# A change to a kernel

A Trainium2 kernel in raw Bass. Each change is traced through the code before it is run; then its result is given, and at the end why.

## The inputs

From the reference program:

~~~python
D_MODEL = 1024
BATCH = 1
SEQ = 512
DEPTH = 1
MIX_DIM = D_MODEL
RWKV_HEADS = 8
RWKV_HEAD_DIM = 64
RWKV_DIM = RWKV_HEADS * RWKV_HEAD_DIM
LORA_W = 64
LORA_A = 64
LORA_G = 128
DIFF_HEADS = 4
DIFF_HEAD_DIM = 64
DIFF_DIM = DIFF_HEADS * 2 * DIFF_HEAD_DIM
RWKV_COLS = 3 * RWKV_DIM + LORA_W + LORA_A + LORA_G
DIFF_COLS = 3 * DIFF_DIM
IN_COLS = RWKV_COLS + DIFF_COLS
Q_BLOCK = 128
D_FF = 2816
CONV_WIDTH = 3
DECAY_SCALE = math.exp(-0.5)
RWKV_LN_EPS = 64e-5
NORM_EPS = 1e-6
SUBLN_EPS = 1e-5
NEG_INF = -1e30
D_CONV = D_MODEL // 2
D_POOL = D_MODEL // 2
D_SC = D_MODEL // 2
CONV_A_K = 31
SC_K = 3
POOL_WINDOWS = (2, 4, 8, 16)
N_POOL_GROUPS = len(POOL_WINDOWS)
POOL_GROUP_DIM = D_POOL // N_POOL_GROUPS
POOL_OUT_DIM = D_MODEL // N_POOL_GROUPS
MAX_WINDOW = max(POOL_WINDOWS)
N_BRANCH = 3
PROJ_SPLITS = (D_CONV, 2 * D_CONV, 2 * D_CONV + D_POOL, 2 * D_CONV + D_POOL + D_SC,
               2 * D_CONV + D_POOL + 2 * D_SC, 2 * D_CONV + D_POOL + 3 * D_SC)
def setup_inputs(seed=0):
    out = dict(first_inputs(seed))
    for name, value in second_inputs(seed + 1).items():
        if name != "x":
            out[name + "_2"] = value
    return out
def setup_inputs(seed=0):
    import zlib
    import numpy as np
    out = dict(_drawn_inputs(seed))
    spreads = {}
    factors = {'k_k': 6.963,
     'ln_x_b': 4.177,
     'lambda_q1': 5.401,
     'conv_b': 2.723,
     'norm_mix_g_2': 3.634,
     'conv_a_b_2': 21.926,
     'ln_a_g_2': 34.076,
     'ln_a_b_2': 30.727,
     'pool_scale_2': 7.391,
     'norm_x_g_2': 8.0,
     'norm_mem_g_2': 8.0,
     'norm_ffn_g_2': 4.288,
     'b_rg_2': 29.867,
     'b_re_2': 49.485,
     'norm_f_g_2': 7.901}
    for name, (base, spread) in spreads.items():
        noise = np.random.default_rng([zlib.crc32(name.encode()), seed]).standard_normal(out[name].shape)
        drawn = base * np.exp(spread * noise) if base else spread * noise
        out[name] = __import__('jax').numpy.asarray(drawn.astype(out[name].dtype))
    for name, factor in factors.items():
        out[name] = (out[name] * factor).astype(out[name].dtype)
    return out
~~~

## The kernel

This version passes the check below. Parts that the changes do not touch are left out, as marked.

~~~python
import math
from contextlib import ExitStack
import concourse.bass as bass
from concourse import mybir
F32 = mybir.dt.float32
F32R = mybir.dt.float32r
ALU = mybir.AluOpType
ACT = mybir.ActivationFunctionType
AX = mybir.AxisListType
P = 128
D = 1024
S = 512
KT = D // P
TT = S // P
# ... lines 15 to 20 stand in the diff
LAM_INIT = 0.8 - 0.6 * math.exp(-0.3 * 0)
CONV_A = 31
TAPS = 11
POOL_PAD = 16
RING = 4
BLK = KT * 2 * P
STAGES = [("in", 13, 26, 14), ("out", 4, 8, 0), ("ffn", 34, 68, 68), ("mix", 12, 24, 24), ("gate", 16, 40, 24),
          ("o", 4, 8, 8), ("kv", 8, 16, 0), ("q", 4, 8, 0), ("xo", 4, 8, 8), ("moe", 48, 96, 96)]
B0, T0, E0, TILES_TO = {}, {}, {}, []
_b = _t = _e = 0
# ... lines 31 to 54 left out
CCOLS = [("ident", P), ("ones", P), ("blk", P), ("eps", 8), ("alibi", S), ("mask_nr", 2 * HD), ("mask_lv", LEVELS * HD),
         ("reset", S), ("spare", S), ("id64", HD), ("invcnt", 4 * POOL_PAD), ("rank", 4),
         ("upto", P), ("count", P), ("token", 2 * TT), ("base", 16)]
BEATS = ["nr", "ak", "l1", "l2", "l3", "l4", "l5", "x", "wu", "gh", "s2", "s3", "y1", "s4", "s5", "s6", "s7",
         "y", "mu", "var"]
# ... lines 60 to 64 left out
    at, out = 0, {}
# ... lines 66 to 71 left out
def build(nc, xT, memT, wstream, params, consts, lora, poolw, normf, out):
    with ExitStack() as ctx:
# ... lines 74 to 76 left out
        KB = 1024
        def at(name, shape, offset, dt=F32):
            assert offset + 4 * math.prod(shape) <= nc.sbuf_usable_end, name
            return nc.alloc_sbuf_tensor_at(name, [P, *shape], dt, offset=offset)
# ... lines 81 to 114 left out
        V = at("V", [4, S], ar + 16 * KB)
# ... lines 116 to 124 left out
        ring = top_of["raw"] + 16 * KB
        AT = at("AT", [TT, S], ring + 40 * KB)
        Wt = [at("Wr", [8, S], top_of["raw"]), at("Wx", [8, S], x_off)]
        AR = at("AR", [TT, 2, P], x_off + 16 * KB)
        BT = at("BT", [S], x_off + 20 * KB)
        KH = at("KH", [S], x_off + 22 * KB)
        BON = at("BON", [S], x_off + 24 * KB)
        AXb = at("AXb", [TT, 2, 2, HD], x_off + 28 * KB)
        Btok = at("Btok", [TT, P], ring)
        Ktok = at("Ktok", [TT, P], ring + 2 * KB)
        Vtok = at("Vtok", [TT, P], ring + 4 * KB)
        Z = at("Z", [TT, P], ring + 6 * KB)
# ... lines 137 to 144 stand in the diff
        STt = [at(f"ST{i}", [NCH, HD], wo[i] + 8 * KB) for i in range(2)]
        HSt = [at(f"HS{i}", [NCH, HD], wo[i] + 14 * KB) for i in range(2)]
        Fo = at("Fo", [KT, S], ar + 32 * KB)
        HH = at("HH", [KT, S], ar, F32R)
        HL = at("HL", [KT, S], ar + 16 * KB, F32R)
        gl = at("gl", [2, S], ar + 48 * KB)
        yv = at("yv", [2, S], ar + 52 * KB)
        cpar = at("cpar", [64], ar + 56 * KB)
        gateg = at("gateg", [4, TT, 4], ar + 56 * KB + 256)
        gcur = at("gcur", [TT, 4], ar + 56 * KB + 512)
# ... lines 155 to 170 left out
        XTK = at("XTK", [TT, D], ar)
        XSL = at("XSL", [4, D], ar + 16 * KB)
        YG = [at("YG0", [TT, 2, S], ar + 16 * KB), at("YG1", [TT, 2, S], x_off)]
# ... lines 174 to 197 left out
        CA = at("CA", [4, S], ar + 32 * KB)
# ... lines 199 to 213 left out
        acc = ctx.enter_context(nc.psum_tensor("acc", [P, 4, S], F32))
        mb = ctx.enter_context(nc.psum_tensor("mb", [P, 4, S], F32))
        def cs(name, a=0, b=None):
            o, w = CO[name]
            return cst[:, o + a:o + (w if b is None else b)]
# ... lines 219 to 221 left out
        ident, ones, blk = cs("ident"), cs("ones"), cs("blk")
# ... lines 223 to 232 left out
        names = ("lam_dot lora_act at_sc at_mx at_e at_p at_t at_te at_o at_sq at_ss at_sd at_done rk_up rk_upg "
                 "rk_sig rk_g rk_kk rk_cum rk_ksq rk_kss rk_kmx rk_ksd rk_exp rk_hat rk_bsum rk_bonus rk_tok "
                 "rk_toke rk_nr rk_ak rk_q rk_qm rk_t rk_tm rk_tt rk_tte rk_x rk_xe rk_wu rk_wue rk_z rk_zs rk_gh "
                 "rk_gs rk_hs rk_s rk_st rk_y rk_ys rk_y1 rk_mu rk_d rk_dsq rk_var op_n op_hi la_rr la_sp rk_sd "
                 "rk_vr rk_vs rk_kr rk_ks at_rr at_sp rk_done mixed act_done gate_raw hid_ready acc_added ch_ready la_in "
# ... lines 238 to 242 left out
        def in_beats(main, side, pairs=4):
            for ct in range(pairs):
                for beat in BEATS:
                    if beat in main:
                        main[beat](ct)
                    for name in SIDE.get(beat, ()):
                        if name in side:
                            side[name](ct + 1)
                        elif name[:-1] in side and name[-1].isdigit():
                            side[name[:-1]](TT * ct + int(name[-1]))
                        elif "head_" + name in side:
# ... lines 254 to 268 left out
        def bank(hh, x):
            return (mb if hh else acc)[:, x if hh else 2 + x, :]
        def rows_bank(g, e=1):
            return acc[:, 0, :] if g == 3 else mb[:, 1 if g else e % 2, :]
        def turn_bank(hh):
            return acc[:, 1 - hh, 0:TT * HD]
        def hp(c):
            return slice(HD * c, HD * c + HD)
# ... lines 277 to 369 left out
        def _(pe):
# ... lines 371 to 375 left out
            def keep_busy(dst, n):
                for _ in range(n):
                    mm(dst[:, 0:P], ident, ones, start=True, stop=True)
# ... lines 379 to 383 left out
            def block_tiles(n, t, slot, bank, xs=(XH, XL), kt=KT, ns=S, need=None):
                begin_block(n, t)
                for k in range(kt):
                    if need is not None:
                        pe.wait_ge(need[0], need[1] + k)
                    for j in range(2):
                        last = mm3(acc[:, (bank + j) % 4, 0:ns], (wh[:, slot, k, j, :], wl[:, slot, k, j, :]),
# ... lines 391 to 412 left out
            def norm_spread(r, nt=TT):
                pe.wait_ge(rs_ready, NARROW[r])
                for t in range(nt):
                    last = mm(mb[:, 1, t * P:(t + 1) * P], rs[:, t:t + 1].to_broadcast([P, P]), ident,
# ... lines 417 to 424 left out
            def raw_blocks(name, r):
                for b in range(2):
                    n, t = B0[name] + b, T0[name] + 2 * b
                    begin_block(n, t)
                    for k in range(KT):
# ... lines 430 to 440 left out
                        elif b == 0 and k == KT - 1:
# ... lines 442 to 448 left out
            def pair_spread(dst, src):
                for t in range(TT):
                    for hh in range(2):
                        last = mm(dst[HD * hh:HD * hh + HD, t * P:(t + 1) * P],
                                  src[:, t, hh:hh + 1].to_broadcast([P, HD]), ident, start=True, stop=True)
                return last
            def keys(ct):
                if ct < 4:
                    pe.wait_ge(s["rk_ksq"], ct + 1)
                    pair_sums(mb[:, 1, 8:16], Wt[ct % 2][:, 5, :]).then_inc(s["rk_kss"], 1)
            def key_spread(ct):
                if ct < 4:
                    pe.wait_ge(s["rk_kr"], ct + 1)
                    pair_spread(bank(1, 1), kn).then_inc(s["rk_ks"], 1)
# ... lines 463 to 465 left out
            keys(0)
            for b in (11, 12):
                token_tiles(B0["in"] + b, T0["in"] + 2 * b, (XH, XL), ((0, 1), (2, 3)))
                if b == 11:
                    key_spread(0)
# ... lines 471 to 483 left out
            def turn(u):
                pe.wait_ge(s["at_p"], u + 1 + (u % TT == 0))
                for j in range(u % TT + 1):
                    last = nc.tensor.transpose(turned_of(u)[:, j * P:(j + 1) * P], SC[:, u % 2, 0, j * P:(j + 1) * P], ident)
                last.then_inc(s["at_t"], 1)
                if u == 4 * TT - 1:
                    keep_busy(acc[:, 2, :], 4)
# ... lines 491 to 501 left out
            def head_spread(h):
                pe.wait_ge(s["at_rr"], h + 1)
                for t in range(TT):
                    last = mm(mb[:, 2, t * P:(t + 1) * P], hn[:, t:t + 1].to_broadcast([P, P]), ident,
                              start=True, stop=True)
                last.then_inc(s["at_sp"], 1)
            def up(ct):
# ... lines 509 to 513 left out
                elif ct == 4:
# ... lines 515 to 518 left out
                mm(bank(0, 1), lor[0:64, 0, c], LO[0:64, :], start=True, stop=True)
                mm(bank(1, 1), lor[64:128, 0, c], LO[64:128, :], start=True, stop=True).then_inc(s["rk_up"], 1)
            def up_gate(ct):
                if ct < 4:
                    pe.wait_ge(s["rk_sig"], ct + 1)
                    mm(bank(0, 1), lor[:, 1, ct * P:(ct + 1) * P], GLO[:, :], start=True,
                       stop=True).then_inc(s["rk_upg"], 1)
            def var_spread(ct):
                pe.wait_ge(s["rk_vr"], ct + 1)
                pair_spread(mb[:, 1, :], vn).then_inc(s["rk_vs"], 1)
            def turned_in(ct, i, a):
                if i:
                    pe.wait_ge(s["rk_toke"], 4 * ct + i)
                for t in range(TT):
                    last = nc.tensor.transpose(acc[:, 3, t * P:(t + 1) * P], a(t), ident)
                last.then_inc(s["rk_tok"], 1)
            def bonus(ct):
                pe.wait_ge(s["rk_toke"], 4 * ct + 4)
                mm(acc[:, 3, :], blk, Wt[ct % 2][:, 3, :], start=True, stop=True).then_inc(s["rk_bsum"], 1)
            def products(hh, x, left):
                ps = hp(hh)
                for t in range(TT):
                    for c in range(2):
                        o = t * P + HD * c
                        last = mm(bank(hh, x)[hp(c), t * P:(t + 1) * P].rearrange("p (a j) -> p a j", a=2),
                                  left[ps, o:o + HD], AR[ps, t, :, hp(c)], start=True, stop=True)
# ... lines 545 to 560 stand in the diff
                if ct:
                    mu(ct - 1)
                else:
                    pe.wait_ge(s["rk_g"], 1)
                pe.wait_ge(s["rk_hat"], 3 * ct + 2)
                for hh in range(2):
                    if hh and ct:
                        pe.wait_ge(s["rk_d"], ct)
                    products(hh, 1, KH).then_inc(s["rk_ak"], 1)
            def by_halves(out_, left, right):
                for t in range(TT):
                    for c in range(2):
                        last = mm(out_[hp(c), t * HD:(t + 1) * HD], left(hp(c), t), right(hp(c), t),
# ... lines 574 to 618 stand in the diff
                pe.wait_ge(s["rk_kmx"], min(ct + 2, 4))
                for hh in range(2):
                    by_halves(mb[:, 1, hh * TT * HD:(hh + 1) * TT * HD], lambda p, t: AKRK[p, hh, t, 0, :],
# ... lines 622 to 628 stand in the diff
                            last = mm(bank(hh, 0)[hp(c), t * P:(t + 1) * P], TTm[hp(c), hh, t, :],
                                      AXb[hp(c), t, hh].rearrange("p a b -> p (a b)"), start=True, stop=True)
                    last.then_inc(s["rk_wu"], 1)
            def gh(ct):
                for hh in range(2):
                    ps = hp(hh)
                    pe.wait_ge(s["rk_wue"], 2 * ct + hh + 1)
                    for c in range(NCH):
                        t, cp = c // 2, hp(c % 2)
                        g, h = slice(t * HD, (t + 1) * HD), slice(256 + t * HD, 256 + (t + 1) * HD)
                        mm(acc[ps, c % 2, g], WU[cp, hh, t, 0:HD], Btok[cp, t, ps], start=True, stop=True)
                        mm(acc[ps, c % 2, h], Btok[cp, t, ps], WU[cp, hh, t, HD:P], start=True, stop=False)
                        last = mm(acc[ps, c % 2, h], Ktok[cp, t, ps], Vtok[cp, t, ps], start=False, stop=True)
# ... lines 642 to 644 left out
                for c in range(2):
                    for t in range(TT):
                        for hh in range(2):
                            last = mm(bank(c, 1)[hp(hh), t * HD:(t + 1) * HD], WU[hp(c), hh, t, 0:HD],
                                      NR[hp(c), hh, t, 1, :], start=True, stop=True)
                    last.then_inc(s["rk_z"], 1)
            def y1(ct):
                for t in range(TT):
                    for c in range(2):
                        for hh in range(2):
                            o = acc[hp(hh), c, t * HD:(t + 1) * HD]
                            mm(o, WU[hp(c), hh, t, HD:P], NR[hp(c), hh, t, 1, :], start=True, stop=False)
                            last = mm(o, Vtok[hp(c), t, hp(hh)], AKRK[hp(c), hh, t, 1, :], start=False,
                                      stop=True)
                last.then_inc(s["rk_y1"], 1)
            def enter(c):
                def run(ct):
# ... lines 662 to 664 left out
                    for hh in range(2):
                        ps = slice(HD * hh, HD * hh + HD)
                        last = mm(mb[ps, 0, 0:HD], GTt[ct % 2][ps, c - 1, :], STt[ct % 2][ps, c - 1, :],
# ... lines 668 to 680 left out
            def y(ct):
# ... lines 682 to 685 left out
                for c in range(1, NCH):
                    for hh in range(2):
                        last = mm(acc[hp(hh), y_bank(ct), c * HD:(c + 1) * HD], STt[ct % 2][hp(hh), c, :],
                                  Z[hp(hh), c // 2, hp(c % 2)], start=True, stop=True)
# ... lines 690 to 693 left out
            def mu(ct):
                pe.wait_ge(s["rk_ys"], ct + 1)
                mm(mean_bank(ct), blk, Wt[ct % 2][:, 0, :], start=True, stop=True).then_inc(s["rk_mu"], 1)
                if ct == 3:
                    out_first((1,))
            def var(ct):
                pe.wait_ge(s["rk_dsq"], ct + 1)
                pair_sums(var_bank(ct), Wt[ct % 2][:, 2, :]).then_inc(s["rk_var"], 1)
                if ct == 3:
                    out_first((2,))
# ... lines 704 to 711 left out
            def last_var(ct):
                if ct == 3:
                    var(ct)
            main = {"nr": nr, "ak": ak, "wu": wu, "gh": gh, "y1": y1, "y": y, "mu": last_mu, "var": last_var}
            main |= {f"l{l}": level(l) for l in range(1, LEVELS)} | {f"s{c}": enter(c) for c in range(2, NCH)}
            in_beats(main, {"scores": scores, "turn": turn, "head_out": head_out, "head_sums": head_sums,
                            "up": up, "up_gate": up_gate})
            var_spread(3)
# ... lines 720 to 775 left out
            for b in range(4):
# ... lines 777 to 781 left out
                elif b == 1:
# ... lines 783 to 787 left out
                elif b == 2:
                    pe.wait_ge(s["la_rr"], 1)
                    for y in range(TT):
                        last = mm(mb[:, 1, y * P:(y + 1) * P], hn[:, y:y + 1].to_broadcast([P, P]), ident,
# ... lines 792 to 817 left out
            def x_turn(u):
# ... lines 819 to 821 left out
                for j in range(2):
                    last = nc.tensor.transpose(mb[:, 2 + u % 2, j * P:(j + 1) * P], PX[:, u % 2, j * P:(j + 1) * P],
                                               ident)
# ... lines 825 to 855 left out
            for t in range(TT):
                last = nc.tensor.transpose(acc[:, t, 0:P], LGT[:, t * P:(t + 1) * P], ident)
            last.then_inc(s["rt_lg"], 1)
            def spread_gate(i, e):
# ... lines 860 to 863 left out
                for t in range(TT):
                    last = mm(mb[:, 2 + e % 2, t * P:(t + 1) * P], gcur[:, t, e:e + 1].to_broadcast([P, P]), ident,
# ... lines 866 to 897 left out
            def gathered(i, first=False, last_group=False):
# ... lines 899 to 903 left out
                def turn_hidden(b):
# ... lines 905 to 909 left out
                    nc.tensor.transpose(mb[:, 2 + b % 2, 0:P], tmp[:, b % 2, P:2 * P], ident).then_inc(s["f_ht"], 1)
# ... lines 911 to 967 left out
            for q in range(8):
# ... lines 969 to 972 left out
                for k in range(4):
                    last = nc.tensor.transpose(mb[:, 2 + q % 2, k * P:(k + 1) * P],
                                               XTG[:, 4 * half + k, t * P:(t + 1) * P], ident)
# ... lines 976 to 1009 left out
        def _(act):
            actv = nc.scalar.activation
            chain_n = [0]
            def link(ins):
                chain_n[0] += 1
                ins.then_inc(achain, 1)
                act.wait_ge(achain, chain_n[0])
            def split_hi_half(n, h, value, tiles):
# ... lines 1018 to 1023 left out
                actv(wh[:, slot, 4 * h:4 * h + 4].rearrange("p a b c -> p (a b c)"),
                     raw[:, slot, h * BLK // 2:(h + 1) * BLK // 2], ACT.Copy).then_inc(hi_done, 1)
            def split_hi(n, value, tiles=None):
# ... lines 1027 to 1033 left out
                actv(wh[:, n % RING].rearrange("p a b c -> p (a b c)"), raw[:, n % RING, :], ACT.Copy).then_inc(hi_done, 1)
# ... lines 1035 to 1045 left out
            def take(t, e, func, bank, ring, scale=1.0):
# ... lines 1047 to 1049 left out
                actv(ev[:, ring, 2:S + 2], acc[:, bank, :], func, scale=scale).then_inc(evac, 1)
            def take_s(t, e, func=ACT.Copy):
                take(t, e, func, t % 4, e % 4)
            def direct(t, dst, src, scale=1.0):
                act.wait_ge(acc_ready, t + 1)
                actv(dst, src, ACT.Copy, scale=scale).then_inc(evac, 1)
# ... lines 1056 to 1059 left out
            def norm_root(r, nt=TT, preload=True):
                if preload:
                    actv(sml[:, 60:61], cs("eps", 0, 1), ACT.Sqrt)
                if r in WIDE:
# ... lines 1064 to 1067 left out
                    actv(sqa[:, :], mb[:, 0, :], ACT.Sqrt, bias=cs("eps", 0, 1), scale=1.0 / D).then_inc(sd_ready, 1)
# ... lines 1069 to 1072 left out
                actv(sd[:, 0:nt], sums, ACT.Sqrt, bias=cs("eps", 0, 1), scale=1.0 / D).then_inc(sd_ready, 1)
            def operand_upper(r, k):
                act.wait_ge(s["op_n"], OPERANDS[r] + k + 1)
                actv(XH[:, k, :], tmp[:, k % 2, :], ACT.Copy).then_inc(s["op_hi"], 1)
            def raw_upper(r, m, gname):
                actv(raw_of(r, m)[0], XT[:, m, :], ACT.Copy, scale=pr(gname, m)).then_inc(s["rx_hi"], 1)
# ... lines 1079 to 1093 left out
            for b in range(13):
                if 0 < b < 10:
                    ahead(B0["in"] + b)
                if b == 10:
# ... lines 1098 to 1103 left out
                    actv(Wt[0][:, 5, :], Wt[0][:, 4, :], ACT.Square).then_inc(s["rk_ksq"], 1)
                elif b == 11:
                    act.wait_ge(s["rk_kss"], 1)
                    actv(kn, mb[:, 1, 8:16].rearrange("p (t h) -> p t h", h=2), ACT.Sqrt).then_inc(s["rk_ksd"], 1)
                    actv(sml[:, 60:61], cs("eps", 0, 1), ACT.Exp)
                for t in (2 * b, 2 * b + 1):
# ... lines 1110 to 1112 left out
                    elif t < 18:
                        direct(t, QT[:, t - 14, :], acc[:, t % 4, :], 0.125)
                    elif t < 22:
# ... lines 1116 to 1128 left out
            def turned(u):
# ... lines 1130 to 1133 left out
                actv(AT[:, 0:i + 1, i * P:(i + 1) * P], turned_of(u).rearrange("p (a b) -> p a b", b=P),
                     ACT.Copy).then_inc(s["at_te"], 1)
# ... lines 1136 to 1138 left out
            def head_root(h):
                act.wait_ge(s["at_ss"], h + 1)
                actv(hn, mb[:, 2, 0:TT], ACT.Sqrt, bias=cs("eps", 1, 2), scale=1.0 / P).then_inc(s["at_sd"], 1)
            def gbuf(ct):
                return ev[:, ct % 2, 2:S + 2]
            def up(ct):
                if ct < 4:
                    W = Wt[ct % 2]
                    act.wait_ge(s["rk_up"], ct + 1)
                    actv(W[:, 0, :], bank(0, 1), ACT.Tanh, bias=pr("w_decay0", ct), scale=0.5)
                    actv(W[:, 1, :], bank(1, 1), ACT.Tanh, bias=pr("w_iclr0", ct), scale=0.5).then_inc(s["rk_sig"], 1)
            def up_gate(ct):
                if ct < 4:
                    W = Wt[ct % 2]
                    act.wait_ge(s["rk_upg"], ct + 1)
                    actv(gbuf(ct), bank(0, 1), ACT.Copy).then_inc(s["rk_g"], 1)
            def key_square(ct):
                if ct < 4:
                    W = Wt[ct % 2]
                    act.wait_ge(s["rk_kk"], ct + 1)
                    actv(W[:, 5, :], W[:, 4, :], ACT.Square).then_inc(s["rk_ksq"], 1)
            def exps(ct):
                if ct < 4:
                    W = Wt[ct % 2]
# ... lines 1163 to 1167 left out
                    actv(sml[:, 60:61], cs("eps", 0, 1), ACT.Sqrt)
# ... lines 1169 to 1174 left out
            def flat(a):
                return a.rearrange("p a b -> p (a b)")
            def copied(ct, i, dst):
                act.wait_ge(s["rk_tok"], 4 * ct + i + 1)
                actv(dst, acc[:, 3, :], ACT.Copy).then_inc(s["rk_toke"], 1)
            def ax(ct):
                for hh in range(2):
                    act.wait_ge(s["rk_x"], 2 * ct + 2)
                    actv(AXb[:, :, hh, 1, :], mb[:, 1, hh * TT * HD:(hh + 1) * TT * HD].rearrange("p (t c) -> p t c", t=TT),
# ... lines 1184 to 1192 stand in the diff
                        if ct:
                            var(ct - 1)
                        roots(ct + 1)
                        act.wait_ge(s["rk_tok"], 4 * ct + 1)
                        actv(AXb[:, :, :, 0, :], acc[:, 3, :].rearrange("p (t h c) -> p t h c", t=TT, h=2),
                             ACT.Copy).then_inc(s["rk_toke"], 1)
                    elif l < LEVELS - 1:
                        if l == 2:
                            actv(sml[:, 60:61], cs("eps", 0, 1), ACT.Exp)
# ... lines 1202 to 1208 left out
                        copied(ct, l - 1, flat((Vtok, Btok, Ktok)[l - 2][:, :, :]))
                    elif l == LEVELS - 1:
                        ax(ct)
                        turned_t(LEVELS)(ct)
                        exp(TT * ct + 2)
                return run
            def wu(ct):
                for hh in range(2):
                    act.wait_ge(s["rk_wu"], 2 * ct + hh + 1)
                    actv(flat(WU[:, hh]), bank(hh, 0), ACT.Copy).then_inc(s["rk_wue"], 1)
            def gh(ct):
                act.wait_ge(s["rk_gh"], 2 * ct + 2)
                actv(HSt[ct % 2][:, :, :].rearrange("p (t a) j -> p a t j", a=2),
                     acc[:, 0:2, 256:512].rearrange("p a (t j) -> p a t j", t=TT), ACT.Copy).then_inc(s["rk_hs"], 1)
            def mu(ct):
                W = Wt[ct % 2]
                act.wait_ge(s["rk_d"], ct + 1)
                actv(W[:, 2, :], W[:, 1, :], ACT.Square).then_inc(s["rk_dsq"], 1)
            def var(ct):
                act.wait_ge(s["rk_var"], ct + 1)
                actv(vn, var_bank(ct)[:, 0:2 * TT].rearrange("p (t h) -> p t h", h=2), ACT.Sqrt, bias=cs("eps", 2, 3),
                     scale=1.0 / HD).then_inc(s["rk_sd"], 1)
            def affine(ct):
                W = Wt[ct % 2]
                act.wait_ge(s["rk_vs"], 2 * ct + 2)
# ... lines 1234 to 1242 left out
            def last_var(ct):
                if ct == 3:
                    var(ct)
# ... lines 1246 to 1248 left out
            main = {"ak": before_mu, "wu": wu, "gh": gh, "mu": last_mu, "var": last_var}
            main |= {f"l{l}": turned_t(l) for l in range(1, LEVELS)}
# ... lines 1251 to 1257 left out
            def taken_out(t, dst):
                actv(dst, acc[:, t % 4, :], ACT.Copy).then_inc(evac, 1)
# ... lines 1260 to 1281 left out
            def group(name, i, hidden):
# ... lines 1283 to 1286 left out
                for b in range(hidden + 4):
# ... lines 1288 to 1290 left out
                    for j in range(0 if taken else 2):
                        func = ACT.Copy
# ... lines 1293 to 1321 left out
            for b in range(12):
                if b:
                    ahead(B0["mix"] + b)
                    for t in (2 * b, 2 * b + 1):
                        take_s(T0["mix"] + t, E0["mix"] + t, ACT.Sigmoid if 4 <= t < 8 and t % 2 else ACT.Copy)
# ... lines 1327 to 1338 left out
            for b in range(4):
# ... lines 1340 to 1350 left out
                elif b == 1:
                    actv(sml[:, 60:61], cs("eps", 0, 1), ACT.Sqrt)
                    act.wait_ge(s["la_var"], 1)
                    actv(hn, mb[:, 1, 0:TT], ACT.Sqrt, bias=cs("eps", 0, 1),
                         scale=2.0 / D).then_inc(s["la_sd"], 1)
                elif b == 2:
# ... lines 1357 to 1399 left out
            def x_parts(b):
                for m in (2 * b, 2 * b + 1):
                    act.wait_ge(x_ready, 24 + m + 1)
                    actv(XRH[:, m, :], XT[:, m, :], ACT.Copy).then_inc(s["rx_hi"], 1)
                    square(56 + m, XT[:, m, :])
            def x_gained(b):
                for m in (2 * b, 2 * b + 1):
                    actv(XTG[:, m, :], XT[:, m, :], ACT.Copy, scale=pr("norm_ffn", m)).then_inc(s["rx_g"], 1)
            def x_turned(u):
# ... lines 1409 to 1412 left out
                actv(PTx[:, :, i * P:(i + 1) * P], mb[:, 2 + u % 2, 0:2 * P].rearrange("p (a b) -> p a b", a=2),
                     ACT.Copy).then_inc(s["xs_te"], 1)
            x_exp(0)
            for u in range(4 * TT):
# ... lines 1417 to 1419 left out
                if u % TT == TT - 1:
                    h = u // TT
                    for v in range(2):
                        act.wait_ge(s["xs_o"], 2 * h + v + 1)
                        actv(XH[:, 2 * h + v, :], acc[:, v, :], ACT.Copy).then_inc(s["xs_hi"], 1)
# ... lines 1425 to 1431 left out
            actv(sml[:, 60:61], cs("eps", 0, 1), ACT.Sqrt)
            act.wait_ge(s["rt_lg"], 1)
            actv(LGT[:, :], mb[:, 2, :], ACT.Copy).then_inc(s["rt_exp"], 1)
            norm_root(7, preload=False)
            actv(sml[:, 61:62], cs("eps", 0, 1), ACT.Exp)
            def slots_upper(i, e):
                act.wait_ge(s["f_tx"], i * 4 + (e + 1))
                pair = 0 if isinstance(i, int) and (i, e) == (0, 1) else 2
                for h in range(2):
                    actv(XH[:, 4 * h:4 * h + 4, e * P:(e + 1) * P], acc[:, pair + h, :].rearrange("p (k c) -> p k c", k=4),
                         ACT.Copy).then_inc(s["f_xh"], 1)
            def gathered(i, first=False, last=False):
# ... lines 1444 to 1449 left out
                def hidden_upper(b):
                    act.wait_ge(s["f_ht"], i * 8 + (b + 1))
                    actv(GHH[:, b, :], mb[:, 2 + b % 2, 0:P], ACT.Copy).then_inc(s["f_hh"], 1)
                def upper_next(b):
                    if b % 2 and not last:
                        slots_upper(i + 1, b // 2)
                    elif b % 2:
                        if b == 1:
                            act.wait_ge(s["stored"], 16 * TT)
                        for h in range(2):
                            act.wait_ge(s["f_tok"], 8 + b + h)
                            actv(XTK[:, b // 2, 512 * h:512 * h + 512], acc[:, 2 + h, :],
                                 ACT.Copy).then_inc(s["f_toke"], 1)
# ... lines 1463 to 1481 left out
                for b in range(4):
# ... lines 1483 to 1486 left out
                    actv(YB[:, h, 0:2, c], mb[:, 2 * (b % 2), :].rearrange("p (e c) -> p e c", e=2),
                         ACT.Copy).then_inc(s["f_ye"], 1)
                    next_block(8 + b, 0)
                    act.wait_ge(acc_ready, i * 24 + (t0 + 16 + 2 * b + 2))
                    actv(YB[:, h, 2:4, c], mb[:, 2 * (b % 2) + 1, :].rearrange("p (e c) -> p e c", e=2),
                         ACT.Copy).then_inc(s["f_ye"], 1)
# ... lines 1493 to 1525 left out
            with act.If(crowded > 0):
# ... lines 1527 to 1532 left out
                for q in range(8):
                    t, half = q // 2, q % 2
                    act.wait_ge(s["f_tok"], q + 9)
                    actv(XTK[:, t, 512 * half:512 * half + 512], acc[:, 2 + q % 2, :],
                         ACT.Copy).then_inc(s["xf_ready"], 1)
# ... lines 1538 to 1548 left out
        def _(dve):
            v = nc.vector
            state = {"sem": dchain, "base": 0, "n": 0}
            def link(ins):
                state["n"] += 1
                ins.then_inc(state["sem"], 1)
# ... lines 1555 to 1651 left out
            dsts = [LO[:, :], GLO[:, :]] + [K[:, c, :] for c in range(4)] + [R[:, c, :] for c in range(4)] \
                + [V[:, c, :] for c in range(4)]
# ... lines 1654 to 1679 left out
            def att_scaled(u):
# ... lines 1681 to 1686 left out
                for c in range(2):
                    link(v.scalar_tensor_tensor(out=SC[:, u % 2, c, 0:w], in0=cs("alibi", S - w, S), scalar=slope,
# ... lines 1689 to 1713 left out
            def decay(ct):
                if ct < 4:
                    W = Wt[ct % 2]
                    dve.wait_ge(s["rk_sig"], ct + 1)
                    link(v.tensor_scalar(W[:, 0, :], W[:, 0, :], -0.5 * DECAY_SCALE, -0.5 * DECAY_SCALE, ALU.mult, ALU.add))
                    v.tensor_tensor_scan(W[:, 2, :], cs("reset"), W[:, 0, :], 0.0, ALU.mult, ALU.add).then_inc(s["rk_cum"], 1)
                    dve.wait_ge(s["rk_cum"], 2 * ct + 1)
                    v.tensor_tensor(W[:, 3, :], W[:, 2, :], W[:, 0, :], ALU.subtract).then_inc(s["rk_cum"], 1)
            def keys(ct):
                if ct < 4:
                    v.tensor_scalar(Wt[ct % 2][:, 4, :], K[:, ct, :], pr("k_k", ct), None,
                                    ALU.mult).then_inc(s["rk_kk"], 1)
            def keys_by_norm(ct):
                if ct < 4:
                    W = Wt[ct % 2]
                    dve.wait_ge(s["rk_ks"], ct + 1)
                    v.tensor_tensor(W[:, 4, :], W[:, 4, :], mb[:, 1, :], ALU.mult).then_inc(s["rk_kmx"], 1)
            def pc_of(ct):
                a = Wt[ct % 2][:, 6, :].rearrange("p (c j) -> p c j", c=NCH)
                return a[:, :, HD - 1:HD].to_broadcast([P, NCH, HD])
# ... lines 1734 to 1736 left out
            def scaled(ct):
                if ct == 4:
                    low(B0["out"])
                else:
                    W = Wt[ct % 2]
# ... lines 1742 to 1751 left out
            def hats(ct):
                if ct < 4:
                    W = Wt[ct % 2]
# ... lines 1755 to 1759 left out
            def hat_r(ct):
                if ct == 4:
                    mix_in((0, 1))
                else:
                    W = Wt[ct % 2]
                    dve.wait_ge(s["rk_exp"], 2 * ct + 1)
                    v.tensor_tensor(AR[:, :, 1, :], by_tok(R[:, ct, :]), by_tok(W[:, 6, :]), ALU.mult)
            def hat(ct):
# ... lines 1768 to 1770 left out
                else:
                    W = Wt[ct % 2]
                    dve.wait_ge(s["rk_exp"], 2 * ct + 2)
                    v.scalar_tensor_tensor(out=AR[:, :, 0, :], in0=by_tok(W[:, 4, :]), scalar=-1.0,
                                           in1=by_tok(W[:, 3, :]), op0=ALU.mult, op1=ALU.mult)
                    v.scalar_tensor_tensor(out=BT[:, :], in0=W[:, 1, :], scalar=0.5, in1=W[:, 7, :], op0=ALU.mult,
                                           op1=ALU.mult).then_inc(s["rk_hat"], 1)
# ... lines 1778 to 1780 left out
            def key_hat(ct):
                v.tensor_tensor(KH[:, :], K[:, ct, :], Wt[ct % 2][:, 7, :], ALU.mult).then_inc(s["rk_hat"], 1)
# ... lines 1783 to 1786 left out
            def ends(ct):
                W = Wt[ct % 2]
                dve.wait_ge(s["rk_hat"], 3 * ct + 2)
                v.tensor_tensor(by_chunk(W[:, 2, :]), by_chunk(KH[:, :]), pc_of(ct), ALU.mult)
                v.tensor_tensor(by_chunk(W[:, 0, :]), by_chunk(BT[:, :]), pc_of(ct), ALU.mult)
                v.scalar_tensor_tensor(out=W[:, 3, :], in0=R[:, ct, :], scalar=pr("r_k", ct), in1=K[:, ct, :],
                                       op0=ALU.mult, op1=ALU.mult).then_inc(s["rk_hat"], 1)
            def bonus(ct):
                dve.wait_ge(s["rk_bsum"], ct + 1)
                v.tensor_tensor(BON[:, :], acc[:, 3, :], V[:, ct, :], ALU.mult).then_inc(s["rk_bonus"], 1)
                link(v.tensor_tensor(GTt[ct % 2][:, :, :], cs("id64").unsqueeze(1).to_broadcast([P, NCH, HD]), pc_of(ct),
                                     ALU.mult))
            def masked(dst, hh, x):
                mask = cs("mask_nr").unsqueeze(1).to_broadcast([P, TT, P])
                v.tensor_tensor(dst[:, hh].rearrange("p t a b -> p t (a b)"), by_tok(bank(hh, x)), mask,
                                ALU.mult)
            def by_tok(a):
                return a.rearrange("p (t c) -> p t c", t=TT)
            def lv(l):
                return cs("mask_lv", l * HD, (l + 1) * HD).unsqueeze(1).to_broadcast([P, TT, HD])
# ... lines 1807 to 1819 stand in the diff
                for hh in range(2):
                    dve.wait_ge(s["rk_ak"], 2 * ct + hh + 1)
# ... lines 1822 to 1831 stand in the diff
                        key_root(ct + 1)
                        att_max(TT * ct)
                    if l == 5:
                        att_scaled(TT * ct + 2)
                    if l == 3:
                        if ct:
                            normed(ct - 1, 0)
                        att_weights(TT * ct)
                    if l == 4:
# ... lines 1841 to 1850 stand in the diff
                        ends(ct)
                    if l == 5:
                        att_top(TT * ct + 2)
                return run
            def gh(ct):
                GT, ST, HS = GTt[ct % 2], STt[ct % 2], HSt[ct % 2]
                dve.wait_ge(s["rk_hs"], ct + 1)
                g2 = GT[:, :, :].rearrange("p (t a) j -> p a t j", a=2)
                v.tensor_tensor(g2, g2, acc[:, 0:2, 0:256].rearrange("p a (t j) -> p a t j", t=TT),
                                ALU.add).then_inc(s["rk_gs"], 1)
                v.tensor_copy(ST[:, 1, :], HS[:, 0, :]).then_inc(s["rk_st"], 1)
                for c in range(2):
                    dve.wait_ge(s["rk_z"], 2 * ct + c + 1)
                    v.tensor_tensor(Z[:, :, hp(c)], by_tok(bank(c, 1)[:, 0:TT * HD]), AR[:, :, 1, hp(c)],
                                    ALU.add).then_inc(s["rk_zs"], 1)
            def y1(ct):
                dve.wait_ge(s["rk_y1"], ct + 1)
                bon = by_tok(BON[:, :])
                for c in range(2):
                    link(v.tensor_tensor(bon[:, :, hp(c)], bon[:, :, hp(c)], by_tok(acc[:, c, 0:TT * HD]),
                                         ALU.add))
                v.tensor_copy(Wt[ct % 2][:, 0, 0:HD], BON[:, 0:HD])
# ... lines 1873 to 1878 left out
            def y(ct):
                dve.wait_ge(s["rk_y"], ct + 1)
                v.tensor_tensor(Wt[ct % 2][:, 0, HD:], acc[:, y_bank(ct), HD:], BON[:, HD:], ALU.add).then_inc(s["rk_ys"], 1)
            def mu(ct):
                W = Wt[ct % 2]
# ... lines 1884 to 1886 left out
            def var(ct):
                dve.wait_ge(s["rk_sd"], 2 * ct + 1)
                v.reciprocal(vn, vn).then_inc(s["rk_vr"], 1)
            def normed(ct, step):
                W = Wt[ct % 2]
                if step == 0:
                    dve.wait_ge(s["rk_vs"], 2 * ct + 1)
                    v.tensor_tensor(W[:, 1, :], W[:, 1, :], mb[:, 1, :], ALU.mult).then_inc(s["rk_vs"], 1)
# ... lines 1895 to 1901 left out
            def last_var(ct):
                if ct == 3:
                    var(ct)
            dve.wait_ge(acc_ready, 20)
            keys(0)
# ... lines 1907 to 1913 left out
            main = {"nr": nr, "ak": ak, "x": bonus, "gh": gh, "y1": y1, "y": y, "mu": last_mu, "var": last_var}
            main |= {f"l{l}": level(l) for l in range(1, LEVELS)} | {f"s{c}": enter(c) for c in range(2, NCH)}
            in_beats(main, {"max": att_max, "weights": att_weights, "head_root": head_root,
                            "decay": decay, "hat_r": hat_r, "scaled": scaled, "hats": hats, "hat": hat, "ends": last_in, "more": more_in})
            dve.wait_ge(s["rk_vs"], 7)
            link(v.tensor_tensor(Wt[1][:, 1, :], Wt[1][:, 1, :], mb[:, 1, :], ALU.mult))
            link(v.tensor_scalar(Wt[1][:, 1, :], Wt[1][:, 1, :], pr("ln_x_w", 3), pr("ln_x_b", 3), ALU.mult, ALU.add))
            v.tensor_tensor(R[:, 3, :], Wt[1][:, 1, :], ev[:, 1, 2:S + 2], ALU.mult).then_inc(s["rk_done"], 1)
# ... lines 1922 to 1945 left out
            def group(name, i, hidden, last=False):
# ... lines 1947 to 1959 left out
                for b in range(hidden):
# ... lines 1961 to 1986 left out
                    elif k or b:
                        low(B0["ffn"] + 12 * i + b + 3)
                dst = Fo if name == "ffn" else XT
                for m in range(KT):
# ... lines 1991 to 2001 left out
                    elif m % 2 and not (last and m == KT - 1):
# ... lines 2003 to 2027 left out
            def tap(c):
                j = taps_done[c]
                x, w = APAD[:, c, j:j + S], pr("conv_a_w", c * CONV_A + j)
                if j == 0:
                    ins = v.tensor_scalar(CA[:, c, :], x, w, pr("conv_a_b", c), ALU.mult, ALU.add)
                else:
                    dve.wait_ge(dchain, state["base"] + taps_at[c])
                    ins = v.scalar_tensor_tensor(out=CA[:, c, :], in0=x, scalar=w, in1=CA[:, c, :],
                                                 op0=ALU.mult, op1=ALU.add)
                state["n"] += 1
                ins.then_inc(dchain, 1)
# ... lines 2039 to 2073 left out
            for g in range(4):
# ... lines 2075 to 2086 left out
                link(v.tensor_tensor(tmp[:, 0, 0:POOL_PAD], cur[:, POOL_PAD:2 * POOL_PAD],
                                     cs("invcnt", g * POOL_PAD, (g + 1) * POOL_PAD), ALU.mult))
# ... lines 2089 to 2355 left out
            def weighted(h, t):
# ... lines 2357 to 2359 left out
                for x in range(2):
                    ins = v.scalar_tensor_tensor(out=XTK[:, t, c], in0=YG[h][:, t, x, :], scalar=wtwo[:, x, t:t + 1],
# ... lines 2362 to 2364 left out
                if h:
                    ins.then_inc(s["xf_ready"], 1)
# ... lines 2367 to 2506 left out
def constants():
# ... lines 2508 to 2512 left out
    lv = [((ih >> l) % 2 == 1) & ((jh >> l) % 2 == 0) & (ih >> (l + 1) == jh >> (l + 1)) for l in range(LEVELS)]
# ... lines 2514 to 2537 left out
~~~

## The check

Each version is built for the chip and then run in the instruction-level simulator with its race detector on. The run must end, and the outputs must be finite and agree with the reference within bounds. A version can fail by a data race, a semaphore race, a deadlock, NaN or inf, wrong values, a read of memory that it has not written, or a refusal by the build. The simulator fills memory that was never written with NaN and refuses most reads of bytes that still belong to an earlier tile.

## Change 1, to the kernel above

~~~diff
--- before.py
+++ after.py
@@ -15,6 +15,7 @@
 HD = 64
 NCH = S // HD
 LEVELS = 6
+QUADRANTS = ((0, 0), (1, 1), (0, 1), (1, 0))
 D_FF = 2816
 N_MEM = 256
 DECAY_SCALE = math.exp(-0.5)
@@ -137,8 +138,9 @@
         NR = at("NR", [2, TT, 2, HD], ring + 8 * KB)
         AKRK = at("AKRK", [2, TT, 2, HD], ring + 16 * KB)
         Qm = at("Qm", [2, TT, HD], ring + 24 * KB)
-        Tm = at("Tm", [2, TT, HD], ring + 28 * KB)
+        Tm = at("Tm", [TT, 2, HD], ring + 28 * KB)
         TTm = at("TTm", [2, TT, HD], ring + 32 * KB)
+        TTh = at("TTh", [TT, 2, HD], ring + 32 * KB)
         WU = at("WU", [2, TT, P], ring + 36 * KB)
         wo = [top_of["raw"], x_off]
         GTt = [at(f"GT{i}", [NCH, HD], wo[i] + 10 * KB) for i in range(2)]
@@ -545,16 +547,18 @@
                 return last
             def nr(ct):
                 pe.wait_ge(s["rk_hat"], 3 * ct + 1)
-                for hh in range(2):
-                    products(hh, 0, BT).then_inc(s["rk_nr"], 1)
-                for hh in range(2):
-                    ps = hp(hh)
-                    for t in range(TT):
-                        for c in range(2):
-                            o = t * P + HD * c
-                            last = mm(turn_bank(hh)[hp(c), t * HD:(t + 1) * HD], AR[ps, t, 0, hp(c)],
-                                      BT[ps, o:o + HD], start=True, stop=True)
-                    last.then_inc(s["rk_q"], 1)
+                for t in range(TT):
+                    for hh, c in QUADRANTS:
+                        ps, o = hp(hh), t * P + HD * c
+                        last = mm(bank(hh, 0)[hp(c), t * P:(t + 1) * P].rearrange("p (a j) -> p a j", a=2),
+                                  BT[ps, o:o + HD], AR[ps, t, :, hp(c)], start=True, stop=True)
+                last.then_inc(s["rk_nr"], 1)
+                for t in range(TT):
+                    for hh, c in QUADRANTS:
+                        ps, o = hp(hh), t * P + HD * c
+                        last = mm(turn_bank(hh)[hp(c), t * HD:(t + 1) * HD], AR[ps, t, 0, hp(c)],
+                                  BT[ps, o:o + HD], start=True, stop=True)
+                last.then_inc(s["rk_q"], 1)
                 if ct:
                     head_spread(ct - 1)
             def ak(ct):
@@ -574,45 +578,56 @@
                                   start=True, stop=True)
                 return last
             def turn_t(hh):
-                by_halves(turn_bank(hh), lambda p, t: Tm[p, hh, t, :],
+                by_halves(turn_bank(hh), lambda p, t: Tm[p, t, hh, :],
                           lambda p, t: ident[p, p]).then_inc(s["rk_tt"], 1)
             def level(l):
                 def run(ct):
-                    for hh in range(2):
-                        pe.wait_ge(s["rk_tm"], 6 * ct * 2 + 2 * (l - 1) + hh + 1)
-                        by_halves(bank(hh, 0), lambda p, t: NR[p, hh, t, 0, :],
-                                  lambda p, t: Tm[p, hh, t, :]).then_inc(s["rk_q"], 1)
-                        turn_t(hh)
-                    if l == 4:
-                        turn(TT * ct)
-                        turn(TT * ct + 1)
-                    for hh in range(2):
-                        pe.wait_ge(s["rk_qm"], 10 * ct + 2 * (l - 1) + hh + 1)
-                        pe.wait_ge(s["rk_tte"], 12 * ct + 2 * (l - 1) + hh + 1)
-                        by_halves(bank(hh, 0), lambda p, t: TTm[p, hh, t, :],
-                                  lambda p, t: Qm[p, hh, t, :]).then_inc(s["rk_t"], 1)
+                    pe.wait_ge(s["rk_tm"], 6 * ct + l)
+                    for t in range(TT):
+                        for hh, c in QUADRANTS:
+                            last = mm(acc[hp(hh), c, t * HD:(t + 1) * HD], NR[hp(c), hh, t, 0, :], Tm[hp(c), t, hh, :],
+                                      start=True, stop=True)
+                    last.then_inc(s["rk_q"], 1)
+                    for t in range(TT):
+                        last = nc.tensor.transpose(acc[:, 2, t * P:(t + 1) * P],
+                                                   Tm[:, t].rearrange("p a b -> p (a b)"), ident)
+                    last.then_inc(s["rk_tt"], 1)
                     if l == 1:
-                        if ct:
-                            var(ct - 1)
-                        keys(ct + 1)
                         turned_in(ct, 0, lambda t: AR[:, t, 0, :])
                     elif l == 2:
-                        if ct:
-                            var_spread(ct - 1)
                         turned_in(ct, 1, lambda t: V[:, ct, t * P:(t + 1) * P])
                     elif l == 3:
-                        if ct:
-                            pe.wait_ge(s["rk_vs"], 2 * ct)
-                        key_spread(ct + 1)
                         pe.wait_ge(s["rk_hat"], 3 * ct + 3)
                         turned_in(ct, 2, lambda t: Wt[ct % 2][:, 0, t * P:(t + 1) * P])
                     elif l == 4:
                         turned_in(ct, 3, lambda t: Wt[ct % 2][:, 2, t * P:(t + 1) * P])
                     else:
                         bonus(ct)
+                    pe.wait_ge(s["rk_qm"], 5 * ct + l)
+                    pe.wait_ge(s["rk_tte"], 7 * ct + l)
+                    for t in range(TT):
+                        for hh, c in QUADRANTS:
+                            last = mm(acc[hp(c), hh, t * HD:(t + 1) * HD], TTh[hp(hh), t, c, :], Qm[hp(hh), c, t, :],
+                                      start=True, stop=True)
+                    last.then_inc(s["rk_t"], 1)
+                    if l == 1:
+                        if ct:
+                            var(ct - 1)
+                        keys(ct + 1)
+                    elif l == 2:
+                        if ct:
+                            var_spread(ct - 1)
+                    elif l == 3:
+                        if ct:
+                            pe.wait_ge(s["rk_vs"], 2 * ct)
+                        key_spread(ct + 1)
+                    elif l == 4:
+                        turn(TT * ct)
+                        turn(TT * ct + 1)
+                    else:
                         ax(ct)
+                        pe.wait_ge(s["rk_tm"], 6 * ct + 6)
                         for hh in range(2):
-                            pe.wait_ge(s["rk_tm"], 12 * ct + 10 + hh + 1)
                             turn_t(hh)
                 return run
             def ax(ct):
@@ -622,7 +637,7 @@
                               lambda p, t: Vtok[p, t, hp(hh)]).then_inc(s["rk_x"], 1)
             def wu(ct):
                 for hh in range(2):
-                    pe.wait_ge(s["rk_tte"], 12 * ct + 10 + hh + 1)
+                    pe.wait_ge(s["rk_tte"], 7 * ct + 5 + hh + 1)
                     pe.wait_ge(s["rk_xe"], 2 * ct + hh + 1)
                     for t in range(TT):
                         for c in range(2):
@@ -1184,9 +1199,14 @@
                          ACT.Copy).then_inc(s["rk_xe"], 1)
             def turned_t(l):
                 def run(ct):
-                    for hh in range(2):
-                        act.wait_ge(s["rk_tt"], 12 * ct + 2 * (l - 1) + hh + 1)
-                        actv(flat(TTm[:, hh]), turn_bank(hh), ACT.Copy).then_inc(s["rk_tte"], 1)
+                    if l < LEVELS:
+                        act.wait_ge(s["rk_tt"], 7 * ct + l)
+                        actv(TTh[:, :, :, :].rearrange("p t a b -> p (t a b)"), acc[:, 2, :],
+                             ACT.Copy).then_inc(s["rk_tte"], 1)
+                    else:
+                        for hh in range(2):
+                            act.wait_ge(s["rk_tt"], 7 * ct + 5 + hh + 1)
+                            actv(flat(TTm[:, hh]), turn_bank(hh), ACT.Copy).then_inc(s["rk_tte"], 1)
                     if l == 1:
                         if ct < 3:
                             act.wait_ge(s["rk_kss"], ct + 2)
@@ -1807,13 +1827,16 @@
             def nr(ct):
                 key_hat(ct)
                 keys(ct + 1)
+                dve.wait_ge(s["rk_nr"], ct + 1)
                 for hh in range(2):
-                    dve.wait_ge(s["rk_nr"], 2 * ct + hh + 1)
                     masked(NR, hh, 0)
-                    dve.wait_ge(s["rk_q"], 12 * ct + hh + 1)
+                dve.wait_ge(s["rk_q"], 6 * ct + 1)
+                for hh in range(2):
                     link(v.tensor_tensor(Qm[:, hh], by_tok(turn_bank(hh)), lv(0), ALU.mult))
-                    v.tensor_tensor(Tm[:, hh], Qm[:, hh], cs("id64").unsqueeze(1).to_broadcast([P, TT, HD]),
-                                    ALU.add).then_inc(s["rk_tm"], 1)
+                for hh in range(2):
+                    ins = v.tensor_tensor(Tm[:, :, hh, :], Qm[:, hh], cs("id64").unsqueeze(1).to_broadcast([P, TT, HD]),
+                                          ALU.add)
+                ins.then_inc(s["rk_tm"], 1)
             def ak(ct):
                 if ct:
                     mu(ct - 1)
@@ -1822,10 +1845,11 @@
                     masked(AKRK, hh, 1)
             def level(l):
                 def run(ct):
-                    for hh in range(2):
-                        dve.wait_ge(s["rk_q"], 12 * ct + 2 * l + hh + 1)
-                        v.tensor_tensor(Qm[:, hh], by_tok(bank(hh, 0)[:, 0:TT * HD]), lv(l),
-                                        ALU.mult).then_inc(s["rk_qm"], 1)
+                    dve.wait_ge(s["rk_q"], 6 * ct + l + 1)
+                    v.tensor_tensor(Qm[:, :, :, :].rearrange("p a t b -> p (a t) b"),
+                                    acc[:, 0:2, 0:TT * HD].rearrange("p a (t b) -> p a t b", t=TT),
+                                    cs("mask_lv", l * HD, (l + 1) * HD).unsqueeze(1).to_broadcast([P, 2 * TT, HD]),
+                                    ALU.mult).then_inc(s["rk_qm"], 1)
                     if ct and l == 2:
                         var(ct - 1)
                     if l == 2:
@@ -1841,10 +1865,10 @@
                         keys_by_norm(ct + 1)
                     if ct and l == 4:
                         normed(ct - 1, 1)
-                    for hh in range(2):
-                        dve.wait_ge(s["rk_t"], 10 * ct + 2 * (l - 1) + hh + 1)
-                        v.tensor_tensor(Tm[:, hh], Tm[:, hh], by_tok(bank(hh, 0)[:, 0:TT * HD]),
-                                        ALU.add).then_inc(s["rk_tm"], 1)
+                    dve.wait_ge(s["rk_t"], 5 * ct + l)
+                    v.tensor_tensor(Tm[:, :, :, :], Tm[:, :, :, :],
+                                    acc[:, 0:2, 0:TT * HD].rearrange("p a (t b) -> p t a b", t=TT),
+                                    ALU.add).then_inc(s["rk_tm"], 1)
                     if l == 1:
                         if ct:
                             head_norm(ct - 1)
~~~

### Trace

1. Hunks in order.
 - Adds `QUADRANTS`, pairs (hh, c).
 - `Tm` becomes [TT, 2, HD]. `TTh` is new, over the same bytes as `TTm`.
 - PE `nr`: two interleaved groups, with one `rk_nr` and one `rk_q` increment instead of two each.
 - PE `turn_t`/`level`: Q products go to acc banks 0/1, full transposes to acc bank 2, and T products to acc banks 0/1. `turned_in`/`bonus` move ahead of the `rk_qm`/`rk_tte` waits; `turn`, `keys`, `var`, `var_spread` and `key_spread` stand after T.
 - PE `wu`: `rk_tte` constant changed.
 - ACT `turned_t`: one 512-wide copy for l<6, the two old copies for l=6.
 - DVE `nr`: merged waits and one `rk_tm` increment; DVE `level`: merged Qm and Tm operations; new counts in both.

2. Algebra and layout. Q: lhsT `NR[hp(c), hh, t, 0, :]`, rhs `Tm[hp(c), t, hh, :]`, result in partitions hp(hh) of bank c. DVE puts bank c into `Qm[:, c]`, so Qm[hp(hh), c, t] holds the Q of (hh, c). Transposing `Tm[:, t]`, 128x128, gives partition (hh, b), column (c, i), which is `TTh[hp(hh), t, c, :]`. The T product TTh.T @ Qm is T @ Q, landing at partitions hp(c), bank hh. The DVE add reads acc as "p t a b" with a = hh, matching Tm. For l=6, `turn_t` reads `Tm[p, t, hh, :]`. The values agree with the old method.

3. Row tiles. For (0,0),(1,1),(0,1),(1,0), Q uses row tile c and bank c; T uses row tile hh and bank hh. Within one group no bank receives two row tiles. In `nr`, bank(hh,0) is acc 2 or mb 0, with row tile hh; turn_bank(hh) is acc 1-hh, also row tile hh. Does a changed row tile meet the previous group? Q at l=1 waits `rk_tm` >= 6ct+1, after DVE consumed `nr`; T waits `rk_qm`, after Q was consumed; the next Q waits `rk_tm` 6ct+l+1, after T was consumed. Those waits separate the groups.

4. Counts, ct=0. `rk_q`: nr 1, levels 2..6; DVE waits 1 and l+1. `rk_tm`: nr 1, levels 2..6; PE waits l, then 6 before the last `turn_t`. `rk_qm` and `rk_t`: 5 each, waited at l. `rk_tt`/`rk_tte`: levels 1..5, then 6, 7; ACT waits 5+hh+1 and `wu` waits the same. At ct=1 the bases are 6, 5, 5, 7; at ct=3 they are 18, 15, 15, 21. No mismatch.

5. Deadlock by the moved calls? `turned_in(ct, 2)` waits `rk_hat` 3ct+3 at l=3. The printed DVE `ends(ct)` follows the level-1 `head_norm` block, behind `rk_t` of level 1, which PE has passed. `bonus` at l=5 waits `rk_toke` 4ct+4; ACT supplies the four from levels 1 to 4, and its level-4 copy itself waits `rk_tok`, now issued earlier. At l=1 ACT waits `rk_kss` and `rk_var` after having given `rk_tte`, so PE gets past T to `keys` and `var`. No cycle in the printed lines; bodies of some side functions are left out.

6. acc bank 2. Its `nr` contents are read by `masked(NR, 0, 0)` before DVE raises `rk_tm`; the level-1 transposes follow that wait. Later transposes follow `rk_tte` of the level before. The final `turn_t` leaves bank 2 alone and `wu` reuses it after `rk_tte`. This use is closed. TTh over TTm: ACT's rewrite at l+1 waits `rk_tt` l+1, which PE raises only after `rk_tm` l+1, raised after T of level l. At l=6 the write to `TTm` follows `rk_tm` 6ct+6 likewise.

7. acc bank 3, touched by the moved `turned_in(ct, 0, ...)`. PE `ak` runs `products(hh, 1, KH)`; bank(0,1) is acc[:, 3, :], full width. DVE `ak` waits `rk_ak` 2ct+1 and reads it in `masked(AKRK, hh, 1)`. Which wait keeps PE off until then? In the old level 1, `turned_in` stood after `pe.wait_ge(s["rk_qm"], 10 * ct + ...)`, and DVE raises `rk_qm` only after its `ak`, so the read was covered.

8. The new level 1 at ct=0: wait `rk_tm` >= 1, Q products, Tm transposes, then `turned_in(0, 0, ...)`. Its own guard is `if i:`, so i=0 waits for nothing, and it writes all 512 columns of acc[:, 3, :]. `rk_tm` = 1 comes from DVE `nr`, which is before DVE `ak`. The first wait covering the AKRK read, `rk_qm` >= 1, now stands behind the write. `AR` and `ident` readiness bring no later DVE wait.

9. Can it overlap? After `rk_tm` = 1, DVE goes to `ak`: `masked(AKRK, 0, 1)` over 512 columns, then hh=1. PE may have finished both `ak` products already, needing only `rk_hat` and `rk_g` for ct=0, so on `rk_tm` it runs 16 small Q products and 4 transposes, then writes bank 3. Nothing orders this against the DVE read. At ct=1 the `rk_d` wait in PE `ak` is met by `mu(ct-1)`, which DVE runs before its masks, so it does not help. The Trainium skill's PSUM page states that a TensorE write and a VectorE read of one bank and quadrant at once are a collision, with no arbitration. The "ak" side-beat table is left out; no printed wait there supplies the order.

10. Other moved calls. `turned_in` for i=1..3 waits `rk_toke`, so ACT has emptied bank 3. `keys`, `var`, `var_spread` and `key_spread` still follow `rk_qm`, so mb bank 1 of AKRK is protected. Only i=0 lost its cover.

11. Operands. The merged DVE multiply gives Qm and mask as [P, 8, 64] but the PSUM input as [P, 2, 4, 64]. Element counts and order match (512). Whether the builder insists on equal shapes is not shown, so this stays a lesser risk. Each DVE operation takes one PSUM tensor; all are fp32.

12. Weighing: counts, layout and algebra hold. The unordered acc bank 3 write against the DVE AKRK read recurs at every ct and is met first at ct=0. The shape difference is only a possible build refusal. The forecast is a data race on PSUM.

Verdict before the run: it fails with a data race (chance of passing: 10 in 100).

### Result

The version failed with a data race.

~~~text
PsumBankConflict: PSUM bank conflict (core 0): PE WRITE(acc) and the earlier DVE READ(acc) both use PSUM bank 3, partitions 0-31, and nothing orders them: the earlier instruction is DVE instruction #110 and engine PE is only synchronized with DVE instructions through #109.
Prior Instruction I-14348 : DVE TensorTensor wait:S[rk_ak]>=1 out=[dt.float32@AKRK_87_set:[[1024, 128], [1, 512]]] in=[dt.float32@acc_set+1536:[[2048, 128], [1, 512]], dt.float32@cst_52_set+904:[[2852, 128], [0, 4], [1, 128]]] op=AluOpType.mult 
Current Instruction I-1621 :  PE Matmult out=[dt.float32@acc_set+1536:[[2048, 128], [1, 128]]] in=[dt.float32@cst_52_set:[[2852, 128], [1, 128]], dt.float32@AR_77_set:[[1024, 128], [1, 128]]] start_tensor_calc=True stop_tensor_calc=True is_transpose=True tile_size=(128, 128) tile_position=(0, 0) 
~~~

## Trying a fix

Steps 7 to 9 found it: DVE #110 is the `AKRK` mask read of acc bank 3 after `rk_ak` >= 1, while PE, ordered only through #109, transposes `AR` there. The repair can put a DVE count beyond `ak` before that write; `rk_qm` at 5 * ct + 1 is one.

~~~diff
--- before.py
+++ after.py
@@ -594,4 +594,5 @@
                     last.then_inc(s["rk_tt"], 1)
                     if l == 1:
+                        pe.wait_ge(s["rk_qm"], 5 * ct + 1)
                         turned_in(ct, 0, lambda t: AR[:, t, 0, :])
                     elif l == 2:
~~~

DVE raises the level-1 `rk_qm` after both masks of `ak`, so the bank 3 write follows them at every ct. DVE needs only `rk_q` 6 * ct + 2 for that, which PE has already issued, so no cycle arises and no count changes. Later `turned_in` calls keep their `rk_toke` waits. What remains is the risk of a second fault, in a left-out side function that uses acc banks 0 to 2; it seems moderate. Chance of passing: 80 in 100.

The patched version passed the check.

The run confirms that the added `rk_qm` wait clears the message and that nothing printed or left out deadlocks on it; the patched version was not run on a chip. The patch cures the fault, since DVE raises that count behind both `ak` masks. It gives up the overlap of the `AR` transposes with those masks and the merged `Qm` multiply. The other moved calls stay early, and the printed code shows no other place to mend. The words "needs only `rk_q` 6 * ct + 2" in the try name the wait of the merged multiply alone: before it DVE also passes the `rk_nr` and `rk_ak` waits, which PE has raised by then too, and side calls whose place is in left-out lines. That none of these side calls closes a cycle rests on the passing run.

## Why change 1 failed

The deciding rule is that a TensorE write to a PSUM bank has to be ordered behind every earlier VectorE read of the same bank and quadrant; the message applies it, and the Trainium skill's PSUM page says that the two engines in one bank and quadrant at once raise an error and are not arbitrated. Before the change, `turned_in` followed the `rk_qm` waits. On a chip the values read can be wrong whenever the two overlap, and an early transpose can also overwrite unread products (not run).

The trace in hindsight. The forecast was right. Steps 7 and 8 decided it, and they hold: `rk_tm` = 1 comes from DVE `nr`, ahead of DVE `ak`, and "i=0 waits for nothing".

The recount of step 9 holds: 16 Q products and 4 transposes stand before the write. The same step leans on left-out lines for where `mu` raises `rk_d` and for the side-beat table; the failing run settles ct=0 only, and the recurrence at later ct was not reached.

Step 11's doubt about [P, 8, 64] against [P, 2, 4, 64] is settled: the program reached the simulator, and the patched version keeps that operation and passes.

To carry over. When a PSUM write is moved ahead of a semaphore wait on the same engine, list every earlier access, read or write, that other engines make to the same bank and quadrants, and check that each one is still ordered before the write by some wait that stands ahead of it.
